# A change to a kernel

A Trainium2 kernel in raw Bass. Each change is traced through the code before it is run; then its result is given, and at the end why.

## The inputs

From the reference program:

~~~python
D_MODEL = 1024
BATCH = 1
SEQ = 512
DEPTH = 2
F_WIDTH = D_MODEL
F_GROUP_DIM = 128
F_GROUPS = F_WIDTH // F_GROUP_DIM
RET_HEADS = 4
RET_DK = D_MODEL // RET_HEADS
RET_DV = D_MODEL // RET_HEADS
RET_QK = RET_HEADS * RET_DK
RET_V = RET_HEADS * RET_DV
CHUNK = 128
ROPE_BASE = 10000.0
DECAY_OFFSET_FWD = 0.0
DECAY_OFFSET_BWD = 0.5
D_FF = 2816
CONV_WIDTH = 3
N_MOD = 6
EPS = 1e-6
IN_SIZES = (F_WIDTH, RET_QK, RET_QK, RET_V, RET_V, D_MODEL, D_MODEL)
D_IN = F_WIDTH + 2 * RET_QK + 2 * RET_V + 2 * D_MODEL
DEPTH_2 = 1
CTX_LEN = 256
GRID_W = 64
N_MOD_2 = 9
M_HEADS = 4
M_HD = 128
M_W = M_HEADS * M_HD
CONV_W = 3
POOL_WINDOWS = (2, 4, 8, 16)
POOL_GROUPS = len(POOL_WINDOWS)
POOL_W = 512
POOL_GW = POOL_W // POOL_GROUPS
MIX_W = M_W + POOL_W
M_COLS = 3 * M_W + 4 * M_HEADS
IN_COLS = M_COLS + POOL_W
_drawn_inputs = setup_inputs
def setup_inputs(seed=0):
    out = dict(first_inputs(seed))
    for name, value in second_inputs(seed + 1).items():
        if name != "x":
            out[name + "_2"] = value
    return out
def setup_inputs(seed=0):
    import zlib
    import numpy as np
    out = dict(_drawn_inputs(seed))
    spreads = {}
    factors = {'norm1_g': 6.387,
     'norm2_g': 5.009,
     'conv_b': 5.343,
     'conv_b_2': 3.691,
     'i_bias_2': 8.0,
     'head_norm_2': 4.978}
    for name, (base, spread) in spreads.items():
        noise = np.random.default_rng([zlib.crc32(name.encode()), seed]).standard_normal(out[name].shape)
        drawn = base * np.exp(spread * noise) if base else spread * noise
        out[name] = __import__('jax').numpy.asarray(drawn.astype(out[name].dtype))
    for name, factor in factors.items():
        out[name] = (out[name] * factor).astype(out[name].dtype)
    return out
~~~

## The kernel

This version passes the check below. Parts that the changes do not touch are left out, as marked.

~~~python
from contextlib import ExitStack
import numpy as np
import concourse.bass as bass
from concourse import mybir
F32 = mybir.dt.float32
F32R = mybir.dt.float32r
ALU = mybir.AluOpType
ACT = mybir.ActivationFunctionType
S = 512
C = 256
D = 1024
DT = 8
FF = 2816
NH = 4
EPS = 1e-6
# ... lines 16 to 18 left out
AHEAD = 2
# ... lines 20 to 39 left out
    def __init__(self, name, sem, plan, step=1):
        self.name, self.sem, self.step, self.n = name, sem, step, 0
# ... lines 42 to 44 left out
    def up(self, *names):
        self.n += self.step
        for name in names:
            self.value[name] = self.n
        return self.step
# ... lines 50 to 55 left out
    def wait_ge(self, signal, *name):
        value = signal.at(name)
        if self.passed.get(signal.name, 0) < value:
            self.passed[signal.name] = value
            self.e.wait_ge(signal.sem, value)
# ... lines 61 to 72 left out
    def take(self, lane, name, signal, *freed):
        i = self.n % self.size
        self.n += 1
        self.wait(lane, i)
        before = self.freed[i]
        self.freed[i] = (signal, freed)
        self.place[name] = i, before and (before[0].name, before[1])
        return i
# ... lines 81 to 92 left out
        self.n, self.d, self.done = 16, 0, {("ada", 0, 0), ("ada", 0, 1)}
# ... lines 94 to 115 left out
        for _ in range(2 if self.d == 0 else 1):
            self.half_step()
    def need(self, *job):
        while job not in self.done:
            self.step()
    def tick(self):
        if self.whole and self.n < len(MODS) and self.vectors(self.n) == 1:
            self.step()
        else:
            self.half_step()
        self.beside()
# ... lines 127 to 137 left out
def program(nc, ws, wm, xT, cT, params, cond, consts, sel_d, out, plan):
# ... lines 139 to 141 left out
    with ctx:
# ... lines 143 to 147 left out
        mm = signal("mm")
        whi, hi, ev, sq = (signal(n) for n in ("whi", "hi", "ev", "sq"))
        wlo, lo, dv, ssq, modv = (signal(n) for n in ("wlo", "lo", "dv", "ssq", "modv"))
        plo, pssq, power, padd, pw = (signal(n) for n in ("plo", "pssq", "pow", "padd", "pw"))
# ... lines 152 to 159 left out
        HH = sb("HH", [128, DT, S], F32R)
        HL = sb("HL", [128, DT, S], F32R)
# ... lines 162 to 165 left out
        X = sb("X", [128, DT, S])
        Z = sb("Z", [128, DT, S])
        SCR = sb("SCR", [128, 7, S])
        SSQ = sb("SSQ", [128, S])
        PAR = sb("PAR", [128, NP])
        MOD = sb("MOD", [128, 2, 48])
        MOD2 = sb("MOD2", [128, 72, 2])
        AB = sb("AB", [128, 8])
        V4 = sb("V4", [128, 8])
        HM = sb("HM", [128, 4])
        OC = sb("OC", [128, 3])
        IDN = sb("IDN", [128, 128])
# ... lines 178 to 187 left out
        CB = sb("CB", [128, 2, 1024], stack=st1)
# ... lines 189 to 202 left out
        PS = [ctx.enter_context(nc.psum_tensor(f"ps{i}", [128, S], F32)) for i in range(8)]
        STAT, DEN = PS[6], PS[7]
# ... lines 205 to 209 left out
        def SA(*name):
            return SCR[:, sa.of(*name), :]
        def SD(*name):
            return SCR[:, 4 + sd.of(*name), :]
# ... lines 214 to 217 left out
        def bank(*name):
            return PS[banks.of(*name)]
        def par(name, i, n=1):
            return PAR[:, PCOLS[name] + i:PCOLS[name] + i + n]
        def slot(i, n=S):
            return GH[:, i, 0:n], GL[:, i, 0:n]
        def hx(k, n=S):
            return HH[:, k, 0:n], HL[:, k, 0:n]
# ... lines 226 to 232 left out
        def xx(t):
# ... lines 234 to 276 left out
            return stage[:, i % NS, :], WH[:, i % NW, :], WL[:, i % NW, :]
        def folded_weights(i):
            name, l, _, q = chunks[i][0]
            return (l, q // 128) if name == "w_rows" else None
        def split_done(i):
# ... lines 282 to 287 stand in the diff
        SCORES = {}
        n = 0
        for w in range(3):
            SCORES["qk", 0, w] = n
            n += 1
# ... lines 293 to 315 left out
        def tensor(e):
            pe = Lane(e)
            cur = {"n": -1, "used": 8}
            def block(*specs):
                if cur["used"] + len(specs) > 8:
                    cur["n"] += 1
                    cur["used"] = 0
                    if dry:
                        chunks.append([])
                if dry:
                    chunks[cur["n"]].extend(specs)
                if cur["used"] == 0:
                    pe.wait_ge(*split_done(cur["n"]))
                a = cur["used"] * 128
                cur["used"] += len(specs)
                b = cur["used"] * 128
                return WH[:, cur["n"] % NW, a:b], WL[:, cur["n"] % NW, a:b]
            def close():
                cur["used"] = 8
            def mm3(o, wh, wl, mh, ml, start, stop, **more):
                e.matmul(o, wh, mh, start=start, stop=False, **more)
                e.matmul(o, wh, ml, start=False, stop=False, **more)
                return e.matmul(o, wl, mh, start=False, stop=stop, **more)
# ... lines 339 to 342 left out
            def done(inst, *names):
                inst.then_inc(mm.sem, mm.up(*names))
                for name in names:
                    upto[name] = cur["n"]
            def take_bank(name, freed_by, *freed):
                return PS[banks.take(pe, name, freed_by, *freed)]
            def lin(name, nk, spec, mov, o, ready=None, bg=True, lows=lo):
                for k in range(nk):
                    if ready:
                        pe.wait_ge(lows, *ready(k))
                    wh, wl = block(spec(k))
# ... lines 354 to 360 left out
            def lin2(names, specs, mov, outs, norm):
                close()
                for k in range(8):
                    mh, ml = mov(k)
                    blocks = [block(*[spec(k) for spec in specs])]
                    pairs = [(blocks[0][0][:, a:a + 128], blocks[0][1][:, a:a + 128]) for a in (0, 128)]
                    pe.wait_ge(hi, "h", norm, k)
                    for (wh, wl), o in zip(pairs, outs):
                        e.matmul(o, wh, mh, start=k == 0, stop=False)
                        e.matmul(o, wl, mh, start=False, stop=False)
                    pe.wait_ge(lo, "h", norm, k)
                    for name, (wh, wl), o in zip(names, pairs, outs):
                        inst = e.matmul(o, wh, ml, start=False, stop=k == 7)
                        if k == 7:
                            ended(inst, name)
                    if k < 7 and cur["used"] == 8:
                        ended(inst)
                walk.tick()
            def several(names, spec, mov, tiles, norm):
                close()
                for k in range(8):
                    mh, ml = mov(k)
                    parts = []
                    for i in range(len(names)):
                        wh, wl = block(spec(i, k))
# ... lines 386 to 392 left out
                    for name, (wh, _, chunk, full), p in zip(names, parts, tiles):
                        inst = e.matmul(p[:, :], wh, ml, start=False, stop=k == 7)
                        if k == 7:
                            inst.then_inc(mm.sem, mm.up(name, ("w", chunk)))
                            upto[name] = cur["n"]
                        elif full:
                            inst.then_inc(mm.sem, mm.up(("w", chunk)))
# ... lines 400 to 402 left out
            stat = {"free": None, "sums": None}
            def stat_free():
                if stat["free"]:
                    s, name = stat["free"]
                    pe.wait_ge(s, *name)
            def warm(n):
                pe.wait_ge(dv, "ones")
                i = banks.n % 6
                banks.wait(pe, i)
                for _ in range(n):
                    e.matmul(PS[i][:, :], ONR[:, 0:1].to_broadcast([128, 128]), ONR[:, 0:1].to_broadcast([128, S]), start=True, stop=True)
            def rms_first(k, n, oc, last):
                if k not in IN_TURN:
                    pe.wait_ge(*added_by(k, last))
                    stat_free()
                    for t in range(n // 128):
                        inst = e.matmul(STAT[:, t:t + 1], SSQ[:, t * 128:t * 128 + 128], OC[:, oc:oc + 1], start=True, stop=True)
                    done(inst, ("ss", k))
                    return
                pe.wait_ge(*(added_by(k, last - 1) if last > 1 else (sq, "sq", k, 0)))
                stat_free()
                for t in range(n // 128):
                    e.matmul(STAT[:, t:t + 1], SSQ[:, t * 128:t * 128 + 128], OC[:, oc:oc + 1],
                             start=t == 0, stop=False, skip_group_check=True)
                pe.wait_ge(sq, "sq", k, last)
                for t in range(n // 128):
                    inst = e.matmul(STAT[:, t:t + 1], SA("sq", k, last)[:, t * 128:t * 128 + 128], OC[:, oc:oc + 1],
                                    start=False, stop=True, skip_group_check=True)
                done(inst, ("ss", k))
            def spread(col, t):
                return e.matmul(STAT[:, t * 128:t * 128 + 128], col.to_broadcast([128, 128]), IDN[:, :], start=True, stop=True)
            def rms_last(k, n, freed_by, *freed):
                pe.wait_ge(power, k)
                pe.wait_ge(idn_in, "idn")
                for t in range(n // 128):
# ... lines 438 to 452 stand in the diff
                    pe.wait_ge(lo, "dft")
                    pe.wait_ge(lo, "uf", l, g)
                    uh, ul = folded(g)
                    for t in range(4):
                        cc = slice(0, 66) if t < 2 else slice(128, 194)
                        mm3(p[:, t * 66:t * 66 + 66], uh[:, t * 128:t * 128 + 128], ul[:, t * 128:t * 128 + 128],
                            CH[:, cc], CL[:, cc], t == 0, False, skip_group_check=True)
                    inst = mm3(p[0:2, 132:198], uh[:, 512:514], ul[:, 512:514], CH[:, 0:66], CL[:, 0:66], False, True,
                               skip_group_check=True)
                    done(inst, ("cd", l, g), *held)
                def gate(what, base, n):
                    p = take_bank((what, l, n), ev, what, l, n)
# ... lines 465 to 471 stand in the diff
                        p = take_bank(("u", l, g), ev, "u", l, g)
                        lin(("u", l, g), 8, lambda k: ("w_in", l, k * 128, g * 128), hx, p[:, :])
                    else:
                        gate("gf", 40, g - 8)
# ... lines 476 to 503 left out
                for n in range(8):
# ... lines 505 to 508 left out
                    wh, wl = block(*[("w_rows", l, q * 128, n * 128) for q in range(4)],
# ... lines 510 to 526 left out
                def part_b(h, first=None, second=None):
                    close()
                    v = [take_bank(("v", l, h, t), lo, "v", l, h, t) for t in range(4)]
                    for k in range(8):
                        wh, wl = block(*[("w_in", l, k * 128, (24 + 2 * h + c) * 128) for c in range(2)])
                        for t in range(4):
                            mh, ml = HH[:, k, t * 128:t * 128 + 128], HL[:, k, t * 128:t * 128 + 128]
# ... lines 534 to 585 left out
                for n in range(8):
                    p = take_bank(("yr", l, n), dv, "yr", l, n)
                    if n > 1:
                        gate("gr", 48, n)
                    lin(("yr", l, n), 8, lambda k: ("w_ret", l, k * 128, n * 128), lambda k: slot(10 + k), p[:, :],
# ... lines 591 to 607 stand in the diff
                def up(c):
                    p = take_bank(("up", l, c), dv, "up", l, c)
                    lin(("up", l, c), 8, lambda k: ("ffn_up", l, k * 128, c * 128), hx, p[:, :])
                for half in range(2):
# ... lines 612 to 628 stand in the diff
            def context_norm():
                yield
                yield
                for t in range(DT):
                    if t % 2:
# ... lines 634 to 706 left out
            def swiglu(who, f, half, n, mov, ready):
                upto["ticks", who, half] = walk.ticks
                for jj in range(11):
                    j0 = half * 11 + jj
# ... lines 711 to 1016 left out
        def scalar(e):
            act = Lane(e)
            at = {"w": 0}
            def weights(name=None, ahead=AHEAD):
                want = -1 if name is None else upto.get(name, -1)
                while at["w"] <= min(want + ahead, len(chunks) - 1):
                    i = at["w"]
                    src, wh, _ = low_stage(i)
# ... lines 1025 to 1034 left out
                    else:
                        act.wait_ge(landed[i % NS], "w", i)
                        if chunks[i][0][0] == "w_middle" and chunks[i][0][1]:
                            act.wait_ge(mm, "yr", 0, 7)
# ... lines 1039 to 1046 left out
            def mod_work(m, d):
                which, l, v, d = MODS[m]
                if which == "cond":
                    b, w = mod_buffer(m)
                    act.wait_ge(modl[b], "m", m)
                    act.wait_ge(modv, "ada", 1, 5)
                    e.activation(CB[:, d, :], w, ACT.Silu).then_inc(ev.sem, ev.up(("cond", d)))
            walk = Walk(load=mod_load, work=mod_work)
            def high(dst, src, *name, **more):
                e.activation(dst, src, ACT.Identity if "bias" in more else ACT.Copy, **more).then_inc(hi.sem, hi.up(name))
            def take(name, freed_by, *freed):
                return SCR[:, sa.take(act, name, freed_by, *freed), :]
            def square(k, t, src, n, first=False):
                if first:
                    if k in FIRST_SQUARE:
                        act.wait_ge(mm, "ss", FIRST_SQUARE[k])
                    e.activation(SSQ[:, 0:n], src, ACT.Square).then_inc(sq.sem, sq.up(("sq", k, t)))
                else:
                    T = take(("sq", k, t), *((mm, "ss", k) if k in IN_TURN and t == (1 if k[0] == "r" else 7) else added_by(k, t)))
                    e.activation(T[:, 0:n], src, ACT.Square).then_inc(sq.sem, sq.up(("sq", k, t)))
            def affine(k, n, dst, bias):
                for t in range(DT):
                    affine_one(k, t, n, dst, bias)
# ... lines 1070 to 1087 stand in the diff
                    high(CH[:, :], DFTF, "dft")
                def dft_high(g):
                    weights(("cd", l, g))
                    act.wait_ge(mm, "cd", l, g)
                    high(spectrum(GH, g), transform(bank("cd", l, g), 0, 64), "cd", l, g, 0)
                    high(middle(GH, g), middle_from(bank("cd", l, g)), "cd", l, g)
                early = EARLY[l]
# ... lines 1095 to 1100 left out
                def fold_high(g):
# ... lines 1102 to 1106 left out
                    elif l:
                        act.wait_ge(mm, "dn", l - 1, 1, 7)
# ... lines 1109 to 1112 left out
                def gate(what, n):
# ... lines 1114 to 1116 left out
                def gate_out(what, n):
                    T = Z[:, n, :] if what == "gf" else take((what, l, n), lo, "mg", l, n)
                    if what == "gf":
                        act.wait_ge(*((dv, "mg", l - 1, 7) if l else (modv, "m", 15)))
# ... lines 1121 to 1220 left out
                for n in range(8):
                    if n > 1:
                        gate("gr", n)
                    weights(("yr", l, n))
                    walk.tick()
                    act.wait_ge(dv, "mg", l, n)
# ... lines 1227 to 1242 stand in the diff
                for half in range(2):
                    for jj in range(11):
                        j0 = half * 11 + jj
                        if j0 == 0:
                            weights(("up", l, 22))
                            walk.tick()
                        for c in (j0, 22 + j0):
# ... lines 1250 to 1254 left out
                            e.activation(T, bank("up", l, c)[:, :], ACT.Identity, scale=par("cw", (l * 3 + 1) * 44 + c),
                                         bias=par("cb", l * 44 + c)).then_inc(ev.sem, ev.up(("up", l, c)))
                        T = SA("up", l, j0)
                        act.wait_ge(dv, "up", l, j0)
                        e.activation(T, T, ACT.Gelu).then_inc(ev.sem, ev.up(("gelu", l, j0)))
                        act.wait_ge(dv, "hid", l, j0)
                        act.wait_ge(mm, *(("o", l, 7) if half == 0 else ("dn", l, 0, 7)))
                        high(GH[:, jj, :], SA("up", l, 22 + j0), "hid", l, half, jj)
                    if half:
# ... lines 1264 to 1272 stand in the diff
                yield
                yield
                act.wait_ge(c_in, "c")
                for t in range(DT):
                    square(("an", 0, 1), t, xc(t), C, first=t == 0)
# ... lines 1278 to 1304 left out
            def out_alone(j, more):
                k = ("ao", j, 0)
                walk.need("mod", 0, 3 * j + 2)
                def bring(t):
                    act.wait_ge(mm, "xs", k, t)
                    e.activation(X[:, t, :], bank("xs", k, t)[:, :], ACT.Copy).then_inc(ev.sem, ev.up(("out+", k, t)))
# ... lines 1311 to 1331 left out
            def swiglu(who, f, half, n, zt):
# ... lines 1333 to 1336 left out
                for jj in range(11):
                    pair = jj == 0 and half == 0
# ... lines 1339 to 1507 left out
                    e.activation(SSQ[:, :], SN("dn", h, 0), ACT.Square).then_inc(sq.sem, sq.up(("hn", h)))
# ... lines 1509 to 1584 left out
        def vector(e):
            dve = Lane(e)
            at = {"w": 0}
            def weights(name=None, ahead=AHEAD):
                want = -1 if name is None else upto.get(name, -1)
                while at["w"] <= min(want + ahead, len(chunks) - 1):
                    i = at["w"]
                    src, wh, wl = low_stage(i)
# ... lines 1593 to 1613 left out
            def mod_work(m, d):
# ... lines 1615 to 1618 left out
                if which == "ada":
                    dve.wait_ge(ev, "silu")
                    bias, res = par("adab", l * 48 + v * 8 + t), MOD[:, l, v * 8 + t:v * 8 + t + 1]
                else:
                    dve.wait_ge(ev, "cond", d)
                    bias, res = par("bmod", v * 16 + 2 * t + d), MOD2[:, v * 8 + t, d:d + 1]
                dve.wait_ge(modl[b], "m", m)
                parts = [(w, CB[:, d, :], w)]
                if d:
                    dve.wait_ge(modv, "m", m, 0, 1)
                if d < walk.vectors(m) - 1:
                    parts = [(w[:, a:a + 512], CB[:, d, a:a + 512], PS[7][:, :]) for a in (0, 512)]
# ... lines 1631 to 1639 left out
            def made(inst, *name):
                inst.then_inc(dv.sem, dv.up(name))
            def take(name, freed_by, *freed):
                return SCR[:, 4 + sd.take(dve, name, freed_by, *freed), :]
            def low(dst, src, high_part, *name):
                dve.wait_ge(hi, *name)
                e.tensor_tensor(dst, src, high_part.bitcast(F32), ALU.subtract).then_inc(lo.sem, lo.up(name))
            def low_of(dst, src, high_part, scalar, op, *name):
                dve.wait_ge(hi, *name)
                e.scalar_tensor_tensor(out=dst, in0=src, scalar=scalar, in1=high_part.bitcast(F32), op0=op,
                                       op1=ALU.subtract).then_inc(lo.sem, lo.up(name))
            def add_square(k, t, n):
                dve.wait_ge(sq, "sq", k, t)
# ... lines 1653 to 1655 left out
                e.tensor_tensor(SSQ[:, 0:n], SSQ[:, 0:n], SA("sq", k, t)[:, 0:n], ALU.add).then_inc(
                    ssq.sem, ssq.up(("sum", k, t)))
            def pair_of_squares(k, t, n):
                A = SA("sq", k, t) if t else SSQ
                dve.wait_ge(sq, "sq", k, t + 1)
                e.tensor_tensor(A[:, 0:n], A[:, 0:n], SA("sq", k, t + 1)[:, 0:n], ALU.add).then_inc(
                    ssq.sem, ssq.up(("pair", k, t)))
            def rms_first(k, n):
                nt = n // 128
                dve.wait_ge(mm, "ss", k)
                if NORMS.index(k):
                    dve.wait_ge(power, NORMS[NORMS.index(k) - 1])
                sums = DEN if k in TILE_SUMS else STAT
                made(e.tensor_scalar(V4[:, 0:nt], sums[:, 0:nt], EPS, None, ALU.add), "eps", k)
# ... lines 1670 to 1672 left out
            def affine(k, n, src, dst, a_col, b_col, *more):
                for _ in affine_steps(k, n, src, dst, a_col, b_col):
                    pass
            def affine_steps(k, n, src, dst, a_col, b_col, at_once=False):
                def low_part(t):
                    low_of(dst(t)[1], SD("aff", k, t)[:, 0:n], dst(t)[0], b_col(t), ALU.add, "h", k, t)
                for t in range(DT):
                    T = take(("aff", k, t), lo, "h", k, t)[:, 0:n]
                    dve.wait_ge(mm, "bc", k)
                    made(e.scalar_tensor_tensor(out=T, in0=src(t), scalar=a_col(t), in1=STAT[:, 0:n], op0=ALU.mult,
                                                op1=ALU.mult), "aff", k, t)
                    if t and not at_once:
                        low_part(t - 1)
                    if t == DT - 1 and not at_once:
                        low_part(t)
                    yield
# ... lines 1689 to 1694 stand in the diff
                walk.whole = True
# ... lines 1696 to 1711 stand in the diff
                    mod_work(0, 0)
                    rms_first(k, S)
                    for m in range(1, 4):
                        mod_work(m, 0)
                    steps = affine_steps(k, S, xx, hx, lambda t: AB[:, t:t + 1], lambda t: MOD[:, l, t:t + 1], True)
                    for t in range(DT):
                        dve.wait_ge(modv, "m", 2 * t)
                        made(e.scalar_tensor_tensor(out=AB[:, t:t + 1], in0=MOD[:, 0, 8 + t:9 + t], scalar=1.0,
                                                    in1=par("n1", t), op0=ALU.add, op1=ALU.mult), "ab", k, t)
                        dve.wait_ge(dv, "ab", k, t)
                        dve.wait_ge(modv, "m", 2 * t + 1)
# ... lines 1723 to 1733 left out
                else:
                    dve.wait_ge(mm, "dn", l - 1, 1, 7)
# ... lines 1736 to 1740 left out
                def dft_low(g):
                    weights(("cd", l, g))
                    dve.wait_ge(hi, "cd", l, g)
                    low(spectrum(GL, g), transform(bank("cd", l, g), 0, 64), spectrum(GH, g), "cd", l, g, 0)
                    low(middle(GL, g), middle_from(bank("cd", l, g)), middle(GH, g), "cd", l, g)
                early = EARLY[l]
# ... lines 1747 to 1764 left out
                def gate(what, n):
# ... lines 1766 to 1845 left out
                def part_d(h):
                    for t in range(2):
                        T = SA("g", l, h, t)
                        dve.wait_ge(sq, "sq", ("r", l, h), t)
# ... lines 1850 to 1853 left out
                def part_e(h):
                    dve.wait_ge(mm, "bc", ("r", l, h))
# ... lines 1856 to 1876 left out
                for n in range(8):
# ... lines 1878 to 1882 left out
                    dve.wait_ge(mm, "yr", l, n)
                    dve.wait_ge(ev, "gr", l, n)
                    made(e.tensor_tensor(T, bank("yr", l, n)[:, :], T, ALU.mult), "yr", l, n)
                    dve.wait_ge(dv, "yr", l, n)
                    made(e.tensor_tensor(T, T, Z[:, n, :], ALU.add), "mg", l, n)
                    low(GL[:, n, :], T, GH[:, n, :], "mg", l, n)
# ... lines 1889 to 1896 stand in the diff
                    if 0 < n < 7:
                        add_square(("n2", l), n, S)
            def conv_ffn(l):
# ... lines 1900 to 1911 stand in the diff
                for half in range(2):
                    for jj in range(11):
                        j0 = half * 11 + jj
                        if j0 == 0:
# ... lines 1916 to 1929 left out
                        dve.wait_ge(ev, "gelu", l, j0)
                        dve.wait_ge(dv, "up", l, 22 + j0)
                        made(e.tensor_tensor(B, A, B, ALU.mult), "hid", l, j0)
                        low(GL[:, jj, :], B, GH[:, jj, :], "hid", l, half, jj)
                    if half:
                        walk.drain()
# ... lines 1936 to 1941 stand in the diff
                        made(e.scalar_tensor_tensor(out=X[:, n, :], in0=bank("dn", l, half, n)[:, :],
                                                    scalar=MOD[:, l, 40 + n:41 + n], in1=X[:, n, :], op0=ALU.mult,
                                                    op1=ALU.add), "x", "dn", l, half, n)
                        if half and 0 < n < 7:
# ... lines 1946 to 1955 left out
            def ada_norm(j, col, n, src, dst):
# ... lines 1957 to 1959 left out
                dve.wait_ge(modv, "mod", 0, 3 * j + 1)
# ... lines 1961 to 1966 left out
                dve.wait_ge(dv, "ab", k)
# ... lines 1968 to 1972 left out
            def ada_out(j, col, res_w, n, zt, xt, more):
                k = ("ao", j, col)
                walk.need("mod", 0, 3 * j + 2)
                dve.wait_ge(modv, "mod", 0, 3 * j + 2)
# ... lines 1977 to 1983 left out
                dve.wait_ge(mm, "bc", k)
# ... lines 1985 to 2030 left out
            def swiglu(who, f, half, n, zt):
# ... lines 2032 to 2039 left out
                for jj in range(11):
                    pair = jj == 0 and half == 0
# ... lines 2042 to 2228 left out
                    made(e.tensor_tensor(A, A, T, ALU.add), "hh", h)
# ... lines 2230 to 2316 left out
        def gpsimd(e):
            pool = Lane(e)
            def root(k, n):
                nt = n // 128
                pool.wait_ge(dv, "eps", k)
                pool.wait_ge(dv, "ones")
                if NORMS.index(k):
                    pool.wait_ge(mm, "bc", NORMS[NORMS.index(k) - 1])
                e.tensor_tensor(V4[:, 4:4 + nt], V4[:, 0:nt], HM[:, 0:nt], ALU.pow).then_inc(power.sem, power.up((k,)))
            def add_square(k, t):
                pool.wait_ge(sq, "sq", k, t)
# ... lines 2328 to 2330 left out
                e.tensor_tensor(SSQ[:, :], SSQ[:, :], SA("sq", k, t), ALU.add).then_inc(pssq.sem, pssq.up(("sum", k, t)))
            def out_one(j, col, n, xt, t):
# ... lines 2333 to 2335 left out
                e.tensor_tensor(xt(t), xt(t), T, ALU.add).then_inc(padd.sem, padd.up(("out+", k, t)))
# ... lines 2337 to 2340 left out
            def low(dst, src, high_part, *name):
                pool.wait_ge(hi, *name)
# ... lines 2343 to 2346 left out
            def weight_sums(l, n):
                i = upto["yf", l, n]
                w = stage[:, i % NS, :]
                before = sd.before("wsum", l, n)
                if before:
                    pool.wait_ge(signals[before[0]], *before[1])
# ... lines 2353 to 2360 stand in the diff
                for h in range(NH):
# ... lines 2362 to 2368 stand in the diff
            def closing_norm():
                yield
                root(("fin",), S)
                yield
                yield
# ... lines 2374 to 2436 left out
        def sync(e):
            sp = Lane(e)
            nch = len(chunks)
            def mod_load(m):
                b, w = mod_buffer(m)
                if m >= 6:
                    sp.wait_ge(modv, "m", mod_before(m))
# ... lines 2444 to 2448 left out
            for t in range(4):
                e.dma_start(X[:, t, :], xT[t]).then_inc(x_in[t].sem, x_in[t].up(("x",)))
            e.dma_start(CB[:, 0, :], cond).then_inc(cond_in.sem, cond_in.up(("cond",)))
            e.dma_start(PAR[:, :], params).then_inc(par_in.sem, par_in.up(("par",)))
            for m in range(6):
                mod_load(m)
                if m == 1:
                    e.dma_start(IDN[:, :], consts[:, 0:128]).then_inc(idn_in.sem, idn_in.up(("idn",)))
# ... lines 2457 to 2476 left out
                        e.dma_start(reciprocal(g), consts[:, 5248 + 512 * g:5760 + 512 * g]).then_inc(sel_in.sem, sel_in.up(("sel",)))
                load(i)
            for t in range(DT):
                s = out_added(("ao", 2, 0), t)
# ... lines 2481 to 2493 stand in the diff
        SLOTS_FREE = {("c", 0): ("dn", 1, 1, 7), ("x", 0): ("sd", "c", 0, 7), ("x", 1): ("sd", "x", 0, 7),
                      ("c", 1): ("sd", "x", 1, 7), ("y", 0): ("sum", 3, 5, 1), ("y", 1): ("sd", "y", 0, 7)}
        def low_by(who):
            return plo if who == "c" else lo
        TILE_SUMS = {("an", 2, 0)}
        def added_by(k, t):
            if k in TILE_SUMS:
                return (ssq, "pair", k, t - 1) if t % 2 and t < 7 else (mm, "sum", k, t)
            return (pssq if k == ("an", 0, 0) and t % 2 else ssq), "sum", k, t
# ... lines 2503 to 2509 left out
        block = ctx.enter_context(nc.Block())
# ... lines 2511 to 2515 left out
def constants():
# ... lines 2517 to 2548 left out
    for g, win in enumerate((2, 4, 8, 16)):
        def window(n):
            m = np.zeros((n, n))
            lo, hi = win // 2, win - 1 - win // 2
# ... lines 2553 to 2560 left out
def kernel(x, c, norm1_g, norm2_g, ada_w, ada_b, w_in, w_fourier, w_ret, w_out, ffn_up, conv_w, conv_b,
# ... lines 2562 to 2568 left out
    gate = np.zeros((1024, 128), np.float32)
# ... lines 2570 to 2635 left out
~~~

## The check

Each version is built for the chip and then run in the instruction-level simulator with its race detector on. The run must end, and the outputs must be finite and agree with the reference within bounds. A version can fail by a data race, a semaphore race, a deadlock, NaN or inf, wrong values, a read of memory that it has not written, or a refusal by the build. The simulator fills memory that was never written with NaN and refuses most reads of bytes that still belong to an earlier tile.

## Change 1, to the kernel above

~~~diff
--- before.py
+++ after.py
@@ -282,6 +282,10 @@
             if chunks[i][0][0] == "poolm" and chunks[i][0][2] == 0:
                 return whi, "w", i
             return wlo, "w", i
+        def half(s):
+            return slice(256 * s, 256 * s + 256)
+        def half_stat(k, s):
+            return bank("hb", k) if s else STAT
         def reciprocal(g):
             return (SCR[:, 5, :], SCR[:, 6, :], SSQ[:, :], TAB[:, 1280:1792])[g]
         WOB = [0, 1, 4, 5, 2, 3, 0, 1]
@@ -438,15 +442,90 @@
                     inst = spread(V4[:, 4 + t:5 + t], t)
                 done(inst, ("bc", k))
                 stat["free"] = (freed_by, freed)
+            def half_sums(k, s):
+                if s:
+                    p = take_bank(("hb", k), dv, "aff", k, 7, 1)
+                else:
+                    pe.wait_ge(*added_by(k, 6))
+                    stat_free()
+                    p = STAT
+                for t in (2 * s, 2 * s + 1):
+                    e.matmul(p[:, t:t + 1], SSQ[:, t * 128:t * 128 + 128], OC[:, 0:1], start=t == 2 * s, stop=False,
+                             skip_group_check=True)
+            def half_last_sums(k, s):
+                p = half_stat(k, s)
+                pe.wait_ge(sq, "sq", k, 7, s)
+                for t in (2 * s, 2 * s + 1):
+                    inst = e.matmul(p[:, t:t + 1], SA("sq", k, 7)[:, t * 128:t * 128 + 128], OC[:, 0:1], start=False, stop=True,
+                                    skip_group_check=True)
+                done(inst, ("ss", k, s), *([("ss", k)] if s else []))
+            def half_spread(k, s):
+                p = half_stat(k, s)
+                pe.wait_ge(power, k, s)
+                for t in (2 * s, 2 * s + 1):
+                    inst = e.matmul(p[:, t * 128:t * 128 + 128], V4[:, 4 + t:5 + t].to_broadcast([128, 128]), IDN[:, :],
+                                    start=True, stop=True)
+                done(inst, ("bc", k, s), *([("bc", k)] if s else []))
+                if s == 0:
+                    stat["free"] = (dv, ("aff", k, 7, 0))
+            def last_tile(k, name, nk, spec, ready, last_at, spread_at):
+                outs = [take_bank((*name, s), dv, "x", *name, s) for s in range(2)]
+                held_blocks = []
+                for s, p in enumerate(outs):
+                    if s:
+                        half_sums(k, 0)
+                    for j in range(nk):
+                        if s == 0:
+                            pe.wait_ge(lo, *ready(j))
+                            held_blocks.append((*block(spec(j)), cur["n"]))
+                        wh, wl, chunk = held_blocks[j]
+                        mh, ml = slot(j)
+                        inst = mm3(p[:, 0:256], wh, wl, mh[:, half(s)], ml[:, half(s)], j == 0, j == nk - 1)
+                        if j == nk - 1:
+                            done(inst, (*name, s), *([name, ("w", chunk)] if s else []))
+                        elif s and held_blocks[j + 1][2] != chunk:
+                            done(inst, ("w", chunk))
+                        if s and j == last_at:
+                            half_last_sums(k, 0)
+                        if s and j == spread_at:
+                            half_spread(k, 0)
+                walk.tick()
+            def halves(k, names, spec, outs):
+                close()
+                parts = []
+                for s in range(2):
+                    for t in range(8):
+                        if s == 0:
+                            parts.append([(*block(spec(i, t)), cur["n"], cur["used"] == 8) for i in range(len(names))])
+                        mh, ml = (x[:, half(s)] for x in hx(t))
+                        pe.wait_ge(hi, "h", k, t, s)
+                        for (wh, wl, _, _), p in zip(parts[t], outs):
+                            e.matmul(p[:, half(s)], wh, mh, start=t == 0, stop=False)
+                            e.matmul(p[:, half(s)], wl, mh, start=False, stop=False)
+                        pe.wait_ge(lo, "h", k, t, s)
+                        for name, (wh, _, chunk, full), p in zip(names, parts[t], outs):
+                            inst = e.matmul(p[:, half(s)], wh, ml, start=False, stop=t == 7)
+                            if s and t == 7:
+                                done(inst, name, ("w", chunk))
+                            elif s and full:
+                                done(inst, ("w", chunk))
+                        if s == 0 and t == 2:
+                            half_sums(k, 1)
+                            half_last_sums(k, 1)
+                        elif s == 0 and t == 5:
+                            half_spread(k, 1)
+                close()
+                walk.tick()
             def token_mix(l):
                 walk.whole = True
                 walk.need("ada", l, 0)
                 walk.need("ada", l, 1)
-                warm(4)
-                rms_first(("n1", l), S, 0, 7)
-                warm(4)
-                rms_last(("n1", l), S, dv, "aff", ("n1", l), 7)
-                warm(4)
+                if l == 0:
+                    warm(4)
+                    rms_first(("n1", l), S, 0, 7)
+                    warm(4)
+                    rms_last(("n1", l), S, dv, "aff", ("n1", l), 7)
+                    warm(4)
                 def channel_dft(g, *held):
                     p = take_bank(("cd", l, g), lo, "cd", l, g)
                     pe.wait_ge(dv, "zero", l)
@@ -465,7 +544,7 @@
                     lin((what, l, n), 8, lambda k: ("w_in", l, k * 128, (base + n) * 128), hx, p[:, :])
                 early = EARLY[l]
                 tiles = [take_bank(("u", l, g), ev, "u", l, g) for g in range(early)]
-                several([("u", l, g) for g in range(early)], lambda g, k: ("w_in", l, k * 128, g * 128), hx, tiles, ("n1", l))
+                (halves if l else several)(*[("n1", 1)] * l, [("u", l, g) for g in range(early)], lambda g, k: ("w_in", l, k * 128, g * 128), *[hx] * (1 - l), tiles, *[("n1", 0)] * (1 - l))
                 for j in range(8):
                     g = early + j
                     if g < 8:
@@ -591,17 +670,15 @@
                         lambda k: ("r", l, k // 2, k % 2))
                 walk.need("ada", l, 2)
                 for n in range(8):
+                    if n == 7:
+                        last_tile(("n2", l), ("o", l, 7), 8, lambda k: ("w_out", l, k * 128, 7 * 128), lambda k: ("mg", l, k), 3, 7)
+                        continue
                     p = take_bank(("o", l, n), dv, "x", "o", l, n)
                     lin(("o", l, n), 8, lambda k: ("w_out", l, k * 128, n * 128), slot, p[:, :], lambda k: ("mg", l, k))
             def conv_ffn(l):
                 walk.whole = False
                 walk.need("ada", l, 3)
                 walk.need("ada", l, 4)
-                warm(4)
-                rms_first(("n2", l), S, 0, 7)
-                warm(4)
-                rms_last(("n2", l), S, dv, "aff", ("n2", l), 7)
-                warm(4)
                 if l:
                     walk.behind.append(context_norm())
                     walk.pace = (1, 2)
@@ -612,17 +689,23 @@
                     for jj in range(11):
                         j0 = half * 11 + jj
                         if j0 == 0:
-                            pair = [take_bank(("up", l, c), dv, "up", l, c) for c in (0, 22)]
-                            lin2([("up", l, 0), ("up", l, 22)],
-                                 [lambda k, c=c: ("ffn_up", l, k * 128, c * 128) for c in (0, 22)], hx,
-                                 [p[:, :] for p in pair], ("n2", l))
+                            pair = [take_bank(("up", l, c), dv, "up", l, c) for c in EARLY_UP]
+                            halves(("n2", l), [("up", l, c) for c in EARLY_UP],
+                                   lambda i, k: ("ffn_up", l, k * 128, EARLY_UP[i] * 128), pair)
                         else:
-                            up(j0)
+                            if j0 == 1:
+                                walk.tick()
+                            else:
+                                up(j0)
                             up(22 + j0)
                     if half:
                         walk.drain()
                     walk.need("ada", l, 5)
                     for n in range(8):
+                        if l == 0 and half and n == 7:
+                            last_tile(("n1", 1), ("dn", l, 1, 7), 11, lambda k: ("ffn_down", l, (11 + k) * 128, 7 * 128),
+                                      lambda k: ("hid", l, 1, k), 3, 8)
+                            continue
                         p = take_bank(("dn", l, half, n), dv, "x", "dn", l, half, n)
                         lin(("dn", l, half, n), 11, lambda k: ("ffn_down", l, (half * 11 + k) * 128, n * 128), slot, p[:, :],
                             lambda k: ("hid", l, half, k))
@@ -1070,18 +1153,37 @@
             def affine_one(k, t, n, dst, bias):
                 act.wait_ge(dv, "aff", k, t)
                 high(dst(t)[0], SD("aff", k, t)[:, 0:n], "h", k, t, bias=bias(t))
+            def halved(k, name, bias, free, early):
+                T = take(("sq", k, 7), mm, "ss", k)
+                def square_half(s):
+                    act.wait_ge(dv, "x", *name, s)
+                    e.activation(T[:, half(s)], X[:, 7, half(s)], ACT.Square).then_inc(sq.sem, sq.up(("sq", k, 7, s)))
+                def high_half(t, s):
+                    act.wait_ge(dv, "aff", k, t, s)
+                    high(hx(t)[0][:, half(s)], SD("aff", k, t, s)[:, 0:256], "h", k, t, s, bias=bias(t))
+                square_half(0)
+                weights(name)
+                act.wait_ge(mm, *free)
+                for t in range(DT):
+                    high_half(t, 0)
+                    if t == 1:
+                        square_half(1)
+                    elif t == 4:
+                        weights(early, ahead=0)
+                for t in range(DT):
+                    high_half(t, 1)
+                    if t == 3:
+                        weights(early, ahead=1)
             def token_mix(l):
                 walk.whole = True
                 walk.need("ada", l, 0)
                 walk.need("ada", l, 1)
                 if l == 0:
                     weights(ahead=AHEAD)
-                k = ("n1", l)
-                if l:
-                    act.wait_ge(mm, "up", l - 1, 43)
-                for t in range(DT):
-                    affine_one(k, t, S, hx, lambda t: MOD[:, l, t:t + 1])
-                    weights((k, t), ahead=0 if l and 3 < t < 6 else 1)
+                    k = ("n1", l)
+                    for t in range(DT):
+                        affine_one(k, t, S, hx, lambda t: MOD[:, l, t:t + 1])
+                        weights((k, t), ahead=1)
                 if l == 0:
                     mod_load(16)
                     act.wait_ge(dft_in, "dft")
@@ -1227,16 +1329,17 @@
                     high(GH[:, n, :], SA("gr", l, n), "mg", l, n)
                 walk.need("ada", l, 2)
                 for n in range(8):
-                    weights(("o", l, n))
+                    weights(("o", l, n), ahead=AHEAD if n < 7 else 1)
                     walk.tick()
+                    if n == 7:
+                        halved(("n2", l), ("o", l, 7), lambda t: MOD[:, l, 24 + t:25 + t], ("yr", l, 7), ("up", l, 1))
+                        continue
                     act.wait_ge(dv, "x", "o", l, n)
                     square(("n2", l), n, X[:, n, :], S, first=n == 0)
             def conv_ffn(l):
                 walk.whole = False
                 walk.need("ada", l, 3)
                 walk.need("ada", l, 4)
-                act.wait_ge(mm, "yr", l, 7)
-                affine(("n2", l), S, hx, lambda t: MOD[:, l, 24 + t:25 + t])
                 if l:
                     walk.behind.append(context_norm())
                     walk.pace = (1, 2)
@@ -1264,9 +1367,12 @@
                         walk.drain()
                     walk.need("ada", l, 5)
                     for n in range(8):
-                        weights(("dn", l, half, n))
+                        last = l == 0 and half and n == 7
+                        weights(("dn", l, half, n), ahead=1 if last else AHEAD)
                         walk.tick()
-                        if half:
+                        if last:
+                            halved(("n1", 1), ("dn", l, 1, 7), lambda t: MOD[:, 1, t:t + 1], ("up", l, 43), ("u", 1, 2))
+                        elif half:
                             act.wait_ge(dv, "x", "dn", l, 1, n)
                             square(("fin",) if l else ("n1", 1), n, X[:, n, :], S, first=n == 0)
             def context_norm():
@@ -1689,6 +1795,41 @@
                     if at_once:
                         low_part(t)
                         yield
+            def halved(k, name, gate, mod, gain, bias, early):
+                def x_half(s):
+                    dve.wait_ge(mm, *name, s)
+                    e.scalar_tensor_tensor(out=X[:, 7, half(s)], in0=bank(*name, s)[:, 0:256], scalar=gate, in1=X[:, 7, half(s)],
+                                           op0=ALU.mult, op1=ALU.add).then_inc(
+                                               dv.sem, dv.up(("x", *name, s), *([("x", *name)] if s else [])))
+                def rms_half(s):
+                    dve.wait_ge(mm, "ss", k, s)
+                    dve.wait_ge(power, NORMS[NORMS.index(k) - 1])
+                    made(e.tensor_scalar(V4[:, 2 * s:2 * s + 2], half_stat(k, s)[:, 2 * s:2 * s + 2], EPS, None, ALU.add), "eps", k, s)
+                def affine_half(t, s):
+                    T = take(("aff", k, t, s), lo, "h", k, t, s)[:, 0:256]
+                    dve.wait_ge(mm, "bc", k, s)
+                    made(e.scalar_tensor_tensor(out=T, in0=X[:, t, half(s)], scalar=AB[:, t:t + 1], in1=half_stat(k, s)[:, half(s)],
+                                                op0=ALU.mult, op1=ALU.mult), "aff", k, t, s)
+                def low_half(t, s):
+                    hh, hl = (x[:, half(s)] for x in hx(t))
+                    low_of(hl, SD("aff", k, t, s)[:, 0:256], hh, bias(t), ALU.add, "h", k, t, s)
+                x_half(0)
+                scale_of(k, mod, gain)
+                rms_half(0)
+                weights(name)
+                dve.wait_ge(dv, "ab", k)
+                for s in range(2):
+                    affine_half(0, s)
+                    for t in range(DT):
+                        if t < 7:
+                            affine_half(t + 1, s)
+                        if s == 0 and t == 0:
+                            x_half(1)
+                        low_half(t, s)
+                        if s == 0 and t == 3:
+                            rms_half(1)
+                        elif t == 4:
+                            weights(early, ahead=s)
             def scale_of(k, mod, gain):
                 made(e.scalar_tensor_tensor(out=AB[:, :], in0=mod, scalar=1.0, in1=gain, op0=ALU.add, op1=ALU.mult), "ab", k)
             def token_mix(l):
@@ -1696,16 +1837,7 @@
                 walk.need("ada", l, 0)
                 walk.need("ada", l, 1)
                 k = ("n1", l)
-                if l:
-                    dve.wait_ge(modv, "ada", l, 1)
-                    scale_of(k, MOD[:, l, 8:16], par("n1", l * 8, 8))
-                    rms_first(k, S)
-                    dve.wait_ge(dv, "ab", k)
-                    steps = affine_steps(k, S, xx, hx, lambda t: AB[:, t:t + 1], lambda t: MOD[:, l, t:t + 1])
-                    for t in range(DT):
-                        next(steps)
-                        weights((k, t), ahead=0 if 3 < t < 7 else 1)
-                else:
+                if l == 0:
                     for t in range(1, 7):
                         add_square(k, t, S)
                     dve.wait_ge(par_in, "par")
@@ -1889,8 +2021,18 @@
                 walk.need("ada", l, 2)
                 dve.wait_ge(modv, "ada", l, 2)
                 for n in range(8):
-                    weights(("o", l, n))
-                    walk.tick()
+                    weights(("o", l, n), ahead=AHEAD if n < 7 else 1)
+                    if n < 7:
+                        walk.tick()
+                    else:
+                        walk.need("ada", l, 3)
+                        walk.need("ada", l, 4)
+                    if n == 7:
+                        dve.wait_ge(modv, "ada", l, 4)
+                        halved(("n2", l), ("o", l, 7), MOD[:, l, 23:24], MOD[:, l, 32:40], par("n2", l * 8, 8),
+                               lambda t: MOD[:, l, 24 + t:25 + t], ("up", l, 1))
+                        walk.tick()
+                        continue
                     dve.wait_ge(mm, "o", l, n)
                     made(e.scalar_tensor_tensor(out=X[:, n, :], in0=bank("o", l, n)[:, :], scalar=MOD[:, l, 16 + n:17 + n],
                                                 in1=X[:, n, :], op0=ALU.mult, op1=ALU.add), "x", "o", l, n)
@@ -1900,12 +2042,6 @@
                 walk.whole = False
                 walk.need("ada", l, 3)
                 walk.need("ada", l, 4)
-                k = ("n2", l)
-                dve.wait_ge(modv, "ada", l, 4)
-                scale_of(k, MOD[:, l, 32:40], par("n2", l * 8, 8))
-                rms_first(k, S)
-                dve.wait_ge(dv, "ab", k)
-                affine(k, S, xx, hx, lambda t: AB[:, t:t + 1], lambda t: MOD[:, l, 24 + t:25 + t])
                 if l:
                     walk.behind.append(context_norm())
                     walk.pace = (1, 2)
@@ -1936,6 +2072,15 @@
                     walk.need("ada", l, 5)
                     dve.wait_ge(modv, "ada", l, 5)
                     for n in range(8):
+                        if l == 0 and half and n == 7:
+                            weights(("dn", l, 1, 7), ahead=1)
+                            walk.need("ada", 1, 0)
+                            walk.need("ada", 1, 1)
+                            dve.wait_ge(modv, "ada", 1, 1)
+                            halved(("n1", 1), ("dn", l, 1, 7), MOD[:, l, 47:48], MOD[:, 1, 8:16], par("n1", 8, 8),
+                                   lambda t: MOD[:, 1, t:t + 1], ("u", 1, 2))
+                            walk.tick()
+                            continue
                         weights(("dn", l, half, n))
                         walk.tick()
                         dve.wait_ge(mm, "dn", l, half, n)
@@ -2353,8 +2498,17 @@
                 pool.wait_ge(landed[i % NS], "w", i)
                 e.tensor_tensor(SD("wsum", l, n), w[:, 0:512], w[:, 512:1024], ALU.add)
                 e.tensor_tensor(w[:, 512:1024], w[:, 0:512], w[:, 512:1024], ALU.subtract).then_inc(pw.sem, pw.up(("wsum", l, n)))
+            def halved(k):
+                def root_half(s):
+                    pool.wait_ge(dv, "eps", k, s)
+                    pool.wait_ge(mm, "bc", NORMS[NORMS.index(k) - 1])
+                    e.tensor_tensor(V4[:, 4 + 2 * s:6 + 2 * s], V4[:, 2 * s:2 * s + 2], HM[:, 0:2], ALU.pow).then_inc(
+                        power.sem, power.up((k, s), *([(k,)] if s else [])))
+                for s in range(2):
+                    root_half(s)
             for l in range(2):
-                root(("n1", l), S)
+                if l == 0:
+                    root(("n1", l), S)
                 for n in range(8):
                     weight_sums(l, n)
                 scores_low(l, 0)
@@ -2362,7 +2516,9 @@
                     root(("r", l, h), S)
                     if h + 1 < NH:
                         scores_low(l, h + 1)
-                root(("n2", l), S)
+                halved(("n2", l))
+                if l == 0:
+                    halved(("n1", 1))
             walk = Walk()
             def context_norm():
                 root(("an", 0, 1), C)
@@ -2481,13 +2637,15 @@
                 sp.wait_ge(*s)
                 e.dma_start(out[t], X[:, t, :]).then_inc(stored.sem, stored.up(("out",)))
             sp.wait_ge(stored, "out")
-        EARLY = [6, 2]
+        EARLY = [6, 3]
+        EARLY_UP = (0, 22, 1)
         BESIDE_OG = [2, 3, 4]
         BESIDE_V2 = [2, 1, 1, 2, 2, 2, 2, 1]
         NORMS = [("n1", 0), *[("r", 0, h) for h in range(NH)], ("n2", 0),
                  ("n1", 1), *[("r", 1, h) for h in range(NH)], ("n2", 1),
                  ("an", 0, 1), ("fin",), ("an", 0, 0), ("ao", 0, 0), ("an", 1, 0), ("ao", 0, 1), ("an", 1, 1),
                  *[("hn", h) for h in range(NH)], ("ao", 1, 0), ("an", 2, 0), ("ao", 2, 0)]
+        HALVED = {("n2", 0), ("n1", 1), ("n2", 1)}
         IN_TURN = {("n1", 0), ("n1", 1), ("n2", 0), ("n2", 1), ("ao", 1, 0), ("an", 2, 0), ("ao", 2, 0),
                    ("r", 0, NH - 1), ("r", 1, NH - 1)}
         FIRST_SQUARE = {k: before for before, k in zip(NORMS, NORMS[1:])}
~~~

### Trace

1. The diff, hunk by hunk.
   - Helpers: `half(s)` gives columns 0:256 or 256:512. `half_stat` gives STAT for s=0 and bank `("hb", k)` for s=1.
   - PE: `half_sums`, `half_last_sums`, `half_spread`, `last_tile`, `halves`. Layer 1's n1 and both n2 lose `warm`, `rms_first`, `rms_last`.
   - PE callers: early u of layer 1, tile 7 of `o`, tile 7 of layer 0's second `dn`, and early up (0, 22, 1).
   - ACT: `halved` squares in halves and writes HH in halves, and `weights` depths change.
   - DVE: `halved` does the X update, eps, affine and low parts in halves, and some ticks move.
   - Pool: `halved` takes two half powers of V4.
   - Constants: EARLY[1] 2→3, EARLY_UP, and HALVED, which no printed line reads.

2. Names and call shapes. Does `for half in range(2)` in `conv_ffn` hide the function? It is local to `conv_ffn`; `halves`, `last_tile` and `halved` are siblings and close over the program's `half`. For l=1, `*[("n1", 1)] * l` passes norm, names, spec, tiles; for l=0 `several` gets names, spec, hx, tiles, norm. Both match their signatures.

3. PSUM bits in `halves`. For one bank, s=0 runs t=0..7 with `start=t == 0` and stops at 7. Then s=1 starts at column 256. That start clears bits over the bank, as the Trainium skill's PSUM page states, but not data, and the first half is already complete. No open sum is lost.

4. Bits in STAT and hb. `half_sums(k, 0)` has start on t=0 only, so column 1 finds its bit clear and overwrites. `half_last_sums` then adds onto both columns without a start. `half_spread(k, 0)` restarts at columns 0:128, over columns 0 and 1 that DVE reads for eps. It first has `pe.wait_ge(power, k, s)`, Pool's power waits `eps`, and eps is the DVE read. hb uses columns 2, 3 and then 256:512 under the same chain.

5. Can PE touch STAT or hb while DVE reads them? After the spread, PE's next STAT use passes `stat_free`, set to `("aff", k, 7, 0)`, the last STAT read. hb's slot is freed by `("aff", k, 7, 1)`, which `affine_half(7, 1)` raises.

6. Bank turns. Six banks rotate. Take `o` 0..6, then (o,7,0) on o1's slot, (o,7,1) on o2's, ups 0, 22, 1 on o3 to o5's, and hb on o6's. Each waits on a `dv "x"` that DVE raises before or independently of this norm. up 23 then needs x_half(0). No take waits on itself.

7. The first-half chain, as a possible cycle. PE finishes s=0 of the tile, DVE does x_half(0), ACT squares, PE at j=3 of s=1 adds the square, DVE eps, Pool power, and PE at j=7 (8 for `dn`) spreads. DVE's `rms_half(0)` precedes `weights(name)`, and ACT's `square_half(0)` precedes its own. PE needs neither of those later splits to reach j=7. x_half(1) follows `affine_half(1, 0)`, while ACT's `square_half(1)` follows `high_half(1, 0)`, so each has its input.

8. The second-half chain. PE at s=0, t=2 waits `sq` half 1, and at t=5 waits power half 1. Three specs per t put block 16, the first of the third chunk, at t=5. DVE does `rms_half(1)` at t=3 and splits that chunk at t=4; ACT splits it after `high_half(4, 0)`. Neither waits for PE's t=5.

9. Weight release. The ring size NW is left out. With three slots, the third early chunk needs the last tile's chunk, released with its s=1 end, before `halves`. The next one, ACT's `ahead=1` at s=1, t=3, needs the first early chunk. Block 7 sits at t=2, so PE releases it at s=1, t=2, needing only `low_half(2, 1)`. For `dn`, tile 7 starts at block 77: j=0..2 in chunk 9, 3..10 in chunk 10. `held_blocks[j + 1][2] != chunk` releases chunk 9 at j=2, and the final `done` releases chunk 10.

10. Moved waits on HH and HL. ACT waits `("yr", l, 7)` for n2 and `("up", 0, 43)` for n1 before any half write, as the removed lines did. DVE's HL writes follow `hi "h"`, so inherit it. PE reads each half after `hi` and `lo` with (t, s). Later `up` calls have no `ready`, but come after `halves` has waited for t=7, s=1.

11. X, V4, AB, SSQ. `affine_half(7, s)` reads X after `mm "bc", k, s`, whose chain runs through ACT's wait on that half's X write, so the same-engine read is ordered by semaphore. The eps write waits the previous norm's `power`, the power write the previous `bc`. Both names are still raised at s=1 by `[(k,)]` and `("bc", k)`. AB is rewritten after earlier affines, whose readers finished before the `hi` and `lo` exchange. SSQ's next writer waits `("ss", k)`, raised only with half 1.

12. Scratch slots. `("aff", k, t, s)` is freed by `lo` of that half; `low_of` itself waits `hi`, so both readers are done. Sixteen takes over three slots need at most two live. `("sq", k, 7)` is freed by `("ss", k)`, after both PE reads.

13. Old names. `("x", *name)`, `name` in mm and `(k,)` in power are raised at the second half. SCR tile counts and X slices are legal: DVE has one PSUM input per instruction, and Pool touches only SBUF.

14. Ticks. At o 7 and dn 7, ACT ticks before `halved` and DVE after. PE ticks once in `last_tile`, and the bare tick at j0=1 replaces `up(1)`'s. Could ACT's load wait on DVE's delayed work? That depends on the half-step and buffer lines, left out. DVE's earlier `need` of ada 3 and 4 covers items 24 to 39, starting at 16; the printed gates, gr, yr and o tiles alone give over 24 ticks, so it should be a no-op. It closes only as far as printed.

15. Weighing. No printed line breaks. The riskiest new access is PE overwriting STAT while other halves are live, closed by `pe.wait_ge(power, k, s)` and `stat["free"] = (dv, ("aff", k, 7, 0))`. What remains is a deadlock through the moved DVE tick or the hidden ring sizes. The version is expected to pass.

Verdict before the run: it passes the check (chance of passing: 77 in 100).

### Result

The version passed the check. It also gave the right result on a Trainium2 chip.

## Why change 1 passed

A near version deadlocked:

~~~text
DeadlockException: Deadlock detected!
simulate(): machine quiescent with 55 timeline(s) still parked — deadlock:
  core 0 I-16614: parked on SemWait { wait: SyncWait { sync_type: semaphore, id: 105, ant_name: Some("s_wlo"), wait_mode: sem_ge_imm, wait_value: Some(86), wait_reg: None }, receive_overhead_ns: 0 }
  core 0 I-18297: parked on SemWait { wait: SyncWait { sync_type: semaphore, id: 107, ant_name: Some("s_dv"), wait_mode: sem_ge_imm, wait_value: Some(182), wait_reg: None }, receive_overhead_ns: 8 }
[cut]
~~~

From that version to this one:

~~~diff
--- before.py
+++ after.py
@@ -1827,5 +1827,5 @@
                             x_half(1)
                         low_half(t, s)
-                        if s == 0 and t == 1:
+                        if s == 0 and t == 3:
                             rms_half(1)
                         elif t == 4:
~~~

The tightest point is where DVE stops mid-loop for the second half's sums. `rms_half(1)` waits on `("ss", k, 1)`. PE raises it only through `if s == 0 and t == 2:` in `halves`, after `pe.wait_ge(lo, "h", k, t, s)` at t=2. DVE must therefore have issued `low_half(2, 0)` first. `if s == 0 and t == 3:` places the wait after `low_half(3, 0)`, one trip beyond what PE needs.

In the near version the condition is `t == 1`. DVE then stops after `low_half(1, 0)`, PE waits for the low part of tile 2, and neither moves.

The message fits. I-18297 is parked on `s_dv` at 182, a counter that DVE raises through `made` and `x_half`. I-16614 is parked on `s_wlo` at 86, likely raised by DVE's low weight splits, which stand behind the stuck wait. The message names no engine and is cut, so the PE/DVE pair comes from the code. The first norm to meet this is likely `("n2", 0)`.

The deciding rule comes from the code: an engine may not wait for a result whose producer needs a later instruction of that same engine.

The trace in hindsight. The forecast was right. Step 8 decided it: it placed PE's use of the second half at t=2 and `rms_half(1)` at t=3. It did not write out that `low_half(2, 0)` must precede `rms_half(1)`, the margin on which the near version broke, so that risk was closed only in part.

Recounted: block 16 at t=5, `dn` tile 7 starting at block 77, and hb taking o6's slot all hold.

Step 9's three-slot ring and step 14's tick count rested on left-out lines. The passing run settles both doubts as to deadlock, and the run on the chip gave the right result too.

To carry over. When a norm is split in halves and woven into a consumer's loop, find the trip at which the consumer raises the second half's signal, and check that the producer issues every part needed up to that trip before it waits on that signal.
